# A change to a kernel

A Trainium2 kernel in raw Bass for eight cores. Each change is traced through the code before it is run; then its result is given, and at the end why.

## The inputs

From the reference program:

~~~python
D_MODEL = 1024
BATCH = 8
SEQ = 2048
DEPTH = 4
DEC_BATCH = 128
DEC_SEQ = 1
N_MIXERS = 2
EXPAND = 2
D_INNER = EXPAND * D_MODEL
A_EXPAND_RATIO = 128
A_HEADS = D_MODEL // A_EXPAND_RATIO
A_DK = A_EXPAND_RATIO
A_DV = D_INNER // A_HEADS
A_CHUNK = 64
B_CHUNK = 128
B_GROUPS = 8
B_DG = D_INNER // B_GROUPS
PLE_DIM = 256
N_A = (DEPTH + 1) // 2
N_B = DEPTH // 2
EPS = 1e-6
def setup_inputs(seed: int = 0) -> dict:
    key = jax.random.key(seed)
    ks = jax.random.split(key, 24)
    nrm = jax.random.normal
    f32 = jnp.float32
    return {
        "x_prompt": nrm(ks[0], (BATCH, SEQ, D_MODEL), f32),
        "x_sample": nrm(ks[1], (DEC_BATCH, DEC_SEQ, D_MODEL), f32),
        "state_hgrn": nrm(ks[2], (N_A, DEC_BATCH, A_HEADS, A_DK, A_DV), f32),
        "p_prompt": nrm(ks[3], (DEPTH, BATCH, SEQ, PLE_DIM), f32),
        "p_sample": nrm(ks[4], (DEPTH, DEC_BATCH, DEC_SEQ, PLE_DIM), f32),
        "norm_mix": 1.0 + 0.05 * nrm(ks[5], (DEPTH, D_MODEL), f32),
        "w_in_a": nrm(ks[6], (N_A, D_MODEL, 3 * D_INNER), f32) * D_MODEL ** -0.5,
        "lb_logits": nrm(ks[7], (N_A, A_HEADS * A_DK), f32),
        "gnorm_a": 1.0 + 0.05 * nrm(ks[8], (N_A, A_DV), f32),
        "w_out_a": nrm(ks[9], (N_A, D_INNER, D_MODEL), f32) * D_INNER ** -0.5,
        "w_in_b": nrm(ks[10], (N_B, D_MODEL, 3 * D_INNER), f32) * D_MODEL ** -0.5,
        "ln_v_g": 1.0 + 0.05 * nrm(ks[11], (N_B, D_INNER), f32),
        "ln_v_b": 0.02 * nrm(ks[12], (N_B, D_INNER), f32),
        "w_spatial": nrm(ks[13], (N_B, B_GROUPS, B_CHUNK, B_CHUNK), f32) * B_CHUNK ** -0.5,
        "b_spatial": 1.0 + 0.1 * nrm(ks[14], (N_B, B_GROUPS, B_CHUNK), f32),
        "w_out_b": nrm(ks[15], (N_B, D_INNER, D_MODEL), f32) * D_INNER ** -0.5,
        "norm_ple": 1.0 + 0.05 * nrm(ks[16], (DEPTH, D_MODEL), f32),
        "w_ple_gate": nrm(ks[17], (DEPTH, D_MODEL, D_MODEL), f32) * D_MODEL ** -0.5,
        "w_ple_proj": nrm(ks[18], (DEPTH, PLE_DIM, D_MODEL), f32) * PLE_DIM ** -0.5,
        "norm_final": 1.0 + 0.05 * nrm(ks[19], (D_MODEL,), f32),
    }
~~~

## The kernel

This version passes the check below. Parts that the changes do not touch are left out, as marked.

~~~python
from contextlib import ExitStack
import numpy as np
import concourse.bass as bass
import concourse.mybir as mybir
from concourse.bass_utils import run_bass_kernel_spmd
F32 = mybir.dt.float32
BF16 = mybir.dt.bfloat16
AF = mybir.ActivationFunctionType
ALU = mybir.AluOpType
NCORES = 8
NTOK = 2048
NS = 16
NT = NTOK + NS
EPS = 1e-6
PW = 1040
# ... lines 16 to 22 left out
def together(main, side):
    for k, st in enumerate(main):
        yield st
        yield from side.get(k, ())
def squares(u, kts):
    return [("nsq", u + (kt,)) for kt in kts]
# ... lines 29 to 52 left out
def both_norms(done, coming):
    side = end_of_norm(done)
# ... lines 55 to 57 left out
def ple_phase(i, p):
# ... lines 59 to 62 left out
    if p == 1:
        yield "out2", (i, p, 1)
# ... lines 65 to 76 left out
    yield from together([("ple", (i, p, 0, m)) for m in range(8)], side)
    if p == 1:
        yield "ple2", (i, p)
    yield from together([("ple", (i, p, 1, m)) for m in range(8)], both_norms(n0, n1))
# ... lines 81 to 87 left out
def mixer_a(i, p):
    def q_parts(n, b):
        c = (i, p, n)
        return [("qq", c + (b,)), ("qf", c + (b,)), ("qs", c + (b,)), ("qr", c + (b,)), ("qk", c + (b,))]
# ... lines 92 to 97 left out
    if p == 1:
# ... lines 99 to 101 left out
        yield "sprep", c0
    yield from qb[2:]
    outs = [("out", (i, p, 0, b, m)) for m in range(8) for b in range(2)]
    if p == 1:
        outs.append(("out2", (i, p, 0)))
    for h in range(8):
# ... lines 108 to 117 left out
        else:
            qa = [[st] for st in q_parts(h + 1, 0)]
            qb = [[st] for st in q_parts(h + 1, 1)]
# ... lines 121 to 134 left out
        if p == 1 and h > 0:
            seq += [("sfin", (i, p, h - 1)), ("tls", (i, p, h - 1))]
# ... lines 137 to 146 left out
        seq += [("rb", c + (1,)), ("tl", c + (0,))] + qa[4] + su[3] + qb[1] + [("ra", c + (3,))] + qb[2]
        if h >= 4 and not last:
            seq += out(1)
        seq += su[4] + so[1] + nv[0] + [("rb", c + (2,))] + qb[3] + su[5] + [("tp", c + (0,))] + nv[1] + su[6] + so[2] + [("rb", c + (3,)), ("tl", c + (1,))]
        seq += nv[2] + su[7] + qb[4]
        if p == 1 and not last:
            seq += [("q2", n), ("vz", n + (8,)), ("sprep", n)]
# ... lines 154 to 156 left out
    if p == 1:
        yield "sfin", (i, p, 7)
        yield "tls", (i, p, 7)
# ... lines 160 to 163 left out
def mixer_b(i, p):
# ... lines 165 to 184 left out
    if p == 1:
        outs.append(("out2", (i, p, 0)))
# ... lines 187 to 192 left out
    yield from together(uz(0) + uz(1), {0: [("bstat", (i, p))], 1: [("bln", (i, p, lt)) for lt in range(4)], 3: [("bln", (i, p, lt)) for lt in range(4, ntile(p))]})
    yield "w", (("wuz", i, p, 2), 0)
    for k in range(2, 16):
        for st in together(uz(k), {0: sp(k - 2)[0:1], 1: sp(k - 2)[1:]}):
            yield st
# ... lines 198 to 217 left out
ORDER = list(order())
def of(stage):
    return [a for st, a in ORDER if st == stage]
def build():
# ... lines 222 to 247 left out
    with es:
# ... lines 249 to 256 left out
        hT = sb("hT", [128, 8, PW])
# ... lines 258 to 263 left out
        C45 = sb("C45", [128, 2, 512])
        TG = [C45[:, 0, :], C45[:, 1, :]]
# ... lines 266 to 270 left out
        ring = [ps("pR%d" % t, [128, 512]) for t in range(4)]
# ... lines 272 to 337 left out
        def products():
            for st, a in ORDER:
                if st in ("qq", "qf", "q2", "vz", "out", "out2", "sprep", "su", "so", "bv", "uz2"):
                    yield (st,) + a
                elif st in ("ple", "ple2"):
                    yield ("g" + st,) + a
                    yield ("p" + st,) + a
                elif st == "uz":
                    yield ("u",) + a
                    yield ("z",) + a
                elif st == "bset" and a[2] == 1:
                    yield ("bc",) + a[:2] + (0,)
                    yield ("bc",) + a[:2] + (1,)
                elif st == "tps":
                    yield ("ts",) + a
                elif st == "nln":
# ... lines 354 to 358 left out
        s_e = [sem("bank%d_read" % t) for t in range(4)]
        def slot(key):
            return (R[key] - 1) % 4
        def read(key):
            return s_e[slot(key)], (R[key] - 1) // 4 + 1
        NRM = number(of("nln"))
        s_sq, s_add, s_rs, s_hn = sems("square", "squares_added", "rstd", "hn")
        PLE = number((st,) + a for st, a in ORDER if st in ("ple", "ple2"))
        s_h = sem("ple_added")
# ... lines 368 to 373 left out
        for key, t in of("w"):
# ... lines 375 to 378 left out
        def w_last(key):
# ... lines 380 to 384 left out
            if kind == "wo":
                return max(R["out", i, p, key[3], 1, key[4] * 4 + 3], R.get(("out2", i, p, key[3]), 0))
# ... lines 387 to 395 left out
        QB = number(of("qk"))
# ... lines 397 to 400 left out
        TR = number([(("k",) + a if st == "ktr" else ("og",) + a) for st, a in ORDER if st in ("ktr", "tp")])
# ... lines 402 to 406 left out
        OSS = number(x for st, a in ORDER for x in ([a[:3] + (2 * a[3],), a[:3] + (2 * a[3] + 1,)] if st == "rb" else [a + (8,)] if st == "sfin" else []))
        OG = number(x for st, a in ORDER for x in ([a] if st == "rb" else [a + (8,)] if st == "sfin" else []))
        TL = number(of("tl"))
        SU = number(of("su"))
        SO = number(of("so"))
        FS = number((st,) + a for st, a in ORDER if st in ("qf", "q2"))
# ... lines 413 to 434 left out
        BST = number(of("bstat"))
        LN = number(of("bln"))
        UZ = number((st,) + a for st, a in ORDER if st in ("uz", "uz2"))
        SP = number((st,) + a for st, a in ORDER if st in ("sp", "sps"))
# ... lines 439 to 449 left out
            def wait_ge(self, s, n):
                if n > self.past.get(s.num, 0):
                    self.h.wait_ge(s, n)
                    self.past[s.num] = n
# ... lines 454 to 456 left out
        def run(stages):
            for st, a in ORDER:
                if st in stages:
                    stages[st](*a)
        def cols(p, b):
            return 512 * b, 512
        def program_pe():
# ... lines 464 to 467 left out
            def bank(key):
                s, n = read(key)
                pe.wait_ge(s, n - 1)
                return ring[slot(key)]
# ... lines 472 to 479 left out
            def proj_q(st, off, i, p, h, b):
# ... lines 481 to 483 left out
                pp = bank((st, i, p, h, b))
# ... lines 485 to 573 left out
            def sprep(i, p, h):
                c = (i, p, h)
                pe.wait_ge(s_smp, 2 * SMP[c])
                pp = bank(("sprep",) + c)
# ... lines 578 to 607 left out
            def out2(i, p, g):
                if i % 2 == 0:
                    pe.wait_ge(*read(("ts", i, p, 4 * g + 3)))
                else:
                    pe.wait_ge(s_gs, SP["sps", i, p, 8 * g + 7])
                pp = bank(("out2", i, p, g))
# ... lines 614 to 620 left out
            def ple(i, p, b, m):
                key = ("wg", i, p, m // 4)
                w = wview(key, 512)
                wp = wview(("wp", i, p), 1024)
                w_ready(key)
                pp = bank(("gple", i, p, b, m))
                c0 = 512 * b
                for kt in range(8):
                    hn_ready("e", i, p, b, kt)
                    ins = mm(pp[:, :], lhsT=w[:, kt, (m % 4) * 128:(m % 4 + 1) * 128], rhs=hn[:, kt, c0:c0 + 512], start=(kt == 0), stop=(kt == 7))
                ins.then_inc(s_r, 1)
                w_ready(("wp", i, p))
                pe.wait_ge(d_p, 16 * (4 * p + i + 1))
                pp = bank(("pple", i, p, b, m))
                mm(pp[:, :], lhsT=wp[:, 0, m * 128:(m + 1) * 128], rhs=pTs[:, 0, c0:c0 + 512], start=True, stop=False)
                mm(pp[:, :], lhsT=wp[:, 1, m * 128:(m + 1) * 128], rhs=pTs[:, 1, c0:c0 + 512], start=False, stop=True).then_inc(s_r, 1)
            def ple2(i, p):
                wp = wview(("wp", i, p), 1024)
                hn_ready("e", i, p, 1)
                pp = bank(("gple2", i, p))
                for m in range(8):
                    w = wview(("wg", i, p, m // 4), 512)
                    for kt in range(8):
                        ins = mm(pp[:, 16 * m:16 * m + 16], lhsT=w[:, kt, (m % 4) * 128:(m % 4 + 1) * 128], rhs=hn[:, kt, 1024:1040], start=(kt == 0), stop=(kt == 7))
                ins.then_inc(s_r, 1)
                pp = bank(("pple2", i, p))
                for m in range(8):
                    for a in range(2):
                        ins = mm(pp[:, 16 * m:16 * m + 16], lhsT=wp[:, a, m * 128:(m + 1) * 128], rhs=pTs[:, a, 1024:1040], start=(a == 0), stop=(a == 1))
                ins.then_inc(s_r, 1)
# ... lines 651 to 697 left out
            run(dict(nln=nln, qq=qq, qf=qf, q2=q2, vz=vz, ktr=ktr, att=att, ra=ra, rb=rb, tp=tp, tps=tps, sprep=sprep, su=su, so=so, out=out, out2=out2,
                     ple=ple, ple2=ple2, bset=bset, bv=bv, uz=uz, uz2=uz2, sp=sp, sps=sps))
        def program_act():
            act = Q(nc.scalar)
            fn = nc.scalar.activation
            def done(key):
                act.wait_ge(*read(key))
            def nsq(kind, i, p, b, kt):
                n = NRM[kind, i, p, b]
                w = width(p, b)
                if kind == "e":
                    done(("out", i, p, 1, b, kt))
                    if w > 512:
                        done(("out2", i, p, 1))
                elif i == 0:
                    act.wait_ge(d_x[b][kt // 2], 16 * (p + 1))
                else:
                    act.wait_ge(s_h, PLE["ple", i - 1, p, b, kt])
                    if w > 512:
                        act.wait_ge(s_h, PLE["ple2", i - 1, p])
# ... lines 718 to 724 left out
                fn(out=t[:, 0:w], in_=hT[:, kt, 512 * b:512 * b + w], func=AF.Square).then_inc(s_sq, 1)
            def nln(kind, i, p, b):
# ... lines 727 to 732 left out
                fn(out=RS[:, 0:512], in_=ring[slot(key)][:, 0:512], func=AF.Ln, bias=EPS, scale=1.0).then_inc(s_e[slot(key)], 1)
                if w > 512:
                    k2 = ("n2",) + u
                    act.wait_ge(s_r, R[k2])
                    fn(out=RS[:, 512:528], in_=ring[slot(k2)][:, 0:16], func=AF.Ln, bias=EPS, scale=1.0).then_inc(s_e[slot(k2)], 1)
                    done(k2)
                done(key)
                fn(out=RS[:, 0:w], in_=RS[:, 0:w], func=AF.Exp, scale=-0.5).then_inc(s_rs, 1)
            def qq(i, p, h, b):
# ... lines 742 to 746 left out
                fn(out=xset(b)[0][:, :], in_=ring[slot(key)][:, :], func=AF.Silu).then_inc(s_e[slot(key)], 1)
            def qf(i, p, h, b):
# ... lines 749 to 758 left out
                fn(out=X[1][:, :], in_=ring[slot(key)][:, :], func=AF.Tanh, scale=0.5).then_inc(s_e[slot(key)], 1)
                done(key)
                j = i // 2
                fn(out=X[2][:, :], in_=X[1][:, :], func=AF.Identity, bias=lbv[:, 2, j, h:h + 1], scale=lbv[:, 1, j, h:h + 1]).then_inc(s_f, 1)
            def q2(i, p, h):
                c = (i, p, h)
                key = ("q2",) + c
                pp = ring[slot(key)]
                act.wait_ge(s_r, R[key])
                old = sample_before(c, 2)
                if old is not None:
                    act.wait_ge(*read(("su",) + old + (7,)))
                    act.wait_ge(s_qp, SMP[old])
                fn(out=qS[:, h % 2, :], in_=pp[:, 0:16], func=AF.Silu)
                if SMP[c] > 1:
                    act.wait_ge(s_f, FS[("q2",) + sample_before(c)])
                fn(out=tS[:, :], in_=pp[:, 16:32], func=AF.Tanh, scale=0.5).then_inc(s_e[slot(key)], 1)
                done(key)
                j = i // 2
                fn(out=fS[:, h % 2, :], in_=tS[:, :], func=AF.Identity, bias=lbv[:, 2, j, h:h + 1], scale=lbv[:, 1, j, h:h + 1]).then_inc(s_f, 1)
            def vz(i, p, h, lt):
# ... lines 780 to 782 left out
                if lt < 8:
                    if before(c) is not None:
                        act.wait_ge(s_og, OG[before(c) + (lt // 2,)])
                    fn(out=szh[:, lt, :], in_=ring[slot(key)][:, 256:512], func=AF.Silu).then_inc(s_e[slot(key)], 1)
                else:
                    if SMP[c] > 2:
                        act.wait_ge(s_og, OG[sample_before(c, 2) + (8,)])
                    fn(out=szs[:, h % 2, :], in_=ring[slot(key)][0:16, 256:512], func=AF.Silu).then_inc(s_e[slot(key)], 1)
# ... lines 791 to 796 left out
            def state_copy(c, t):
# ... lines 798 to 807 left out
                fn(out=Sb[:, t % NSB, :], in_=Sf[:, h % 2, :], func=AF.Copy, scale=mch[:, h % 2, t:t + 1]).then_inc(s_sb, 1)
            def state_end(c, t):
                i, p, h = c
                if t == 0 and p == 0:
                    act.wait_ge(d_sp[h % 2], 16 * (state_turn(c) - 1))
                if c + (t,) in SBN:
                    act.wait_ge(s_sb, SBN[c + (t,)])
                act.wait_ge(s_u, U[c + (t,)])
                fn(out=Sf[:, h % 2, :], in_=Sx[:, t % 2, :], func=AF.Copy, scale=lch[:, h % 2, t:t + 1]).then_inc(s_st, 1)
            def ra(i, p, h, j):
                c = (i, p, h)
                if j == 0 and p == 1:
                    state_copy(c, 0)
                for t in (2 * j, 2 * j + 1):
                    state_end(c, t)
                    if t < 7:
                        state_copy(c, t + 1)
            def rb(i, p, h, j):
                c = (i, p, h)
                act.wait_ge(s_o, RB[c + (j,)])
                if before(c) is not None:
                    act.wait_ge(s_tr, TR[("og",) + before(c) + (j // 2,)])
                    act.wait_ge(s_re, TL[before(c) + (j // 2,)] - 2)
                for e in range(2):
                    lt = 2 * j + e
                    fn(out=og[:, lt, :], in_=pO[:, 256 * e:256 * e + 256], func=AF.Square, scale=1.0 / 16.0, accum_out=ssq[:, h % 2, lt:lt + 1]).then_inc(s_ss, 1)
            def sfin(i, p, h):
                c = (i, p, h)
                done(("so",) + c + (3,))
                if SMP[c] > 1:
                    act.wait_ge(s_r, R[("ts",) + sample_before(c)])
                fn(out=ogs[:, :], in_=osb[:, :], func=AF.Square, scale=1.0 / 16.0, accum_out=ssq[0:16, h % 2, 8:9]).then_inc(s_ss, 1)
            def su(i, p, h, g):
                a = (i, p, h, g)
                n = SU[a]
                act.wait_ge(d_in[pair_tile(a)], 16 * pair_turn(a))
                if n > 4:
                    old = sus[n - 5]
                    act.wait_ge(s_r, R[("so",) + old[:3] + (old[3] // 2,)])
                s0 = (2 * g) % 8
                nc.scalar.copy(out=snb[:, s0:s0 + 2, :], in_=ssm[pair_tile(a)][:, :, :]).then_inc(s_sn, 1)
            def tp(i, p, h, q):
                c = (i, p, h)
                j = i // 2
                act.wait_ge(s_tr, TR[("og",) + c + (q,)])
                if i == 0 and p == 1:
                    act.wait_ge(d_y, 32)
                for e in range(2):
                    ins = fn(out=gT[:, 2 * h + e, q * 512:(q + 1) * 512], in_=pTr[:, e * 512:(e + 1) * 512], func=AF.Copy, scale=csb[:, C_GN + j * 2 + e:C_GN + j * 2 + e + 1])
                ins.then_inc(s_trd, 1)
            def tps(i, p, h):
                c = (i, p, h)
                j = i // 2
                key = ("ts",) + c
                act.wait_ge(s_r, R[key])
                pp = ring[slot(key)][:, 0:16].bitcast(BF16)
                for e in range(2):
                    ins = fn(out=gT[:, 2 * h + e, 1024:1040], in_=pp[:, 16 * e:16 * e + 16], func=AF.Copy, scale=csb[:, C_GN + j * 2 + e:C_GN + j * 2 + e + 1])
                ins.then_inc(s_e[slot(key)], 1)
            def gate(st, a, n):
                key = ("g" + st,) + a
# ... lines 869 to 875 stand in the diff
                gate("ple2", a, 128)
            def bv(i, p, vc, lt):
                key = ("bv", i, p, vc, lt)
                k = BV[key[1:]]
# ... lines 880 to 886 stand in the diff
                fn(out=t[0:M, :], in_=ring[slot(key)][0:M, :], func=AF.Gelu_apprx_tanh, accum_out=st1[0:M, lt, vc:vc + 1]).then_inc(s_e[slot(key)], 1)
                done(key)
                fn(out=junkB[0:M, :], in_=t[0:M, :], func=AF.Square, accum_out=st2[0:M, lt, vc:vc + 1]).then_inc(s_g2, 1)
            def uz(i, p, k, b):
                n = UZ["uz", i, p, k, b]
                ku, kz = ("u", i, p, k, b), ("z", i, p, k, b)
                tu, tz = (C[0], C[1]) if n % 2 == 0 else (C[2], C[3])
                act.wait_ge(s_r, R[ku])
                act.wait_ge(s_gz, n - 2)
                fn(out=tu[:, :], in_=ring[slot(ku)][:, :], func=AF.Gelu_apprx_tanh).then_inc(s_e[slot(ku)], 1)
                act.wait_ge(s_r, R[kz])
                fn(out=tz[:, :], in_=ring[slot(kz)][:, :], func=AF.Tanh, scale=0.5).then_inc(s_tz, 1)
            def uz2(i, p, k):
                n = UZ["uz2", i, p, k]
                key = ("uz2", i, p, k)
                tu, tz = (C[0], C[1]) if n % 2 == 0 else (C[2], C[3])
                act.wait_ge(s_r, R[key])
                act.wait_ge(s_gz, n - 2)
                fn(out=tu[:, 0:16], in_=ring[slot(key)][:, 0:16], func=AF.Gelu_apprx_tanh)
                fn(out=tz[:, 0:16], in_=ring[slot(key)][:, 16:32], func=AF.Tanh, scale=0.5).then_inc(s_tz, 1)
            nrm = of("nln")
            sus = of("su")
            act.wait_ge(s_setup, 1)
            fn(out=lbv[:, 0, 1, :], in_=lbv[:, 0, 1, :], func=AF.Sigmoid).then_inc(s_lb, 1)
            run(dict(nsq=nsq, nln=nln, qq=qq, qf=qf, q2=q2, vz=vz, ktr=ktr, ra=ra, rb=rb, sfin=sfin, su=su, tp=tp, tps=tps, ple=ple, ple2=ple2, bv=bv, uz=uz, uz2=uz2))
        def program_dve():
            dve = Q(nc.vector)
            tt = nc.vector.tensor_tensor
            stt = nc.vector.scalar_tensor_tensor
            ts = nc.vector.tensor_scalar
            cp = nc.vector.tensor_copy
            X_AX = mybir.AxisListType.X
            def done(key):
                dve.wait_ge(*read(key))
            def nsq(kind, i, p, b, kt):
                if kt < 4:
                    return
                n = NRM[kind, i, p, b]
                w = width(p, b)
                dve.wait_ge(s_sq, 8 * (n - 1) + kt + 1)
                dve.wait_ge(s_add, 7 * (n - 1) + kt - 1)
                tt(out=SQ[0][:, 0:w], in0=SQ[0][:, 0:w], in1=SQ[1 + kt % 2][:, 0:w], op=ALU.add).then_inc(s_add, 1)
            def nhn(kind, i, p, b, q):
                n = NRM[kind, i, p, b]
                w = width(p, b)
                wbase = {"m": C_NMIX + 8 * i, "e": C_NPLE + 8 * i, "f": C_NFIN}[kind]
                dst = yst if kind == "f" else hn
                dve.wait_ge(s_rs, n)
                for kt in (2 * q, 2 * q + 1):
                    stt(out=dst[:, kt, 512 * b:512 * b + w], in0=hT[:, kt, 512 * b:512 * b + w], scalar=csb[:, wbase + kt:wbase + kt + 1],
                        in1=RS[:, 0:w], op0=ALU.mult, op1=ALU.mult).then_inc(s_hn, 1)
            def qs(i, p, h, b):
                c = (i, p, h)
                n = QS[c + (b,)]
                X = xset(b)
                dve.wait_ge(s_f, FS[("qf",) + c + (b,)])
                dve.wait_ge(s_scan, n - 1)
                if h == 0 and b == 0:
                    nc.vector.memset(ssq[:, :, :], 1.0)
# ... lines 946 to 949 left out
                nc.vector.tensor_tensor_scan(out=X[1][:, :], data0=X[2][:, :], data1=d1[:, :], initial=0.0, op0=ALU.mult, op1=ALU.max).then_inc(s_scan, 1)
            def halves(t):
                return t[:, :].rearrange("p (c a t) -> p c a t", a=2, t=64)
            def qr(i, p, h, b):
# ... lines 954 to 966 left out
                tt(out=first, in0=first, in1=mi[:, b, :].unsqueeze(2).to_broadcast([128, 4, 64]), op=ALU.mult).then_inc(s_m2, 1)
                dve.wait_ge(s_m2, n)
                nc.vector.reciprocal(out=X[3][:, :], in_=X[1][:, :]).then_inc(s_rec, 1)
            def qk(i, p, h, b):
# ... lines 971 to 977 left out
                stt(out=ktil[:, 512 * b:512 * b + 512], in0=X[2][:, :], scalar=-1.0, in1=X[3][:, :], op0=ALU.add, op1=ALU.mult).then_inc(s_kk, 1)
            def q2(i, p, h):
# ... lines 980 to 983 left out
                if old is not None:
                    dve.wait_ge(s_r, R[("sprep",) + old])
                ts(out=kkS[:, h % 2, :], in0=fS[:, h % 2, :], scalar1=-1.0, scalar2=1.0, op0=ALU.mult, op1=ALU.add).then_inc(s_smp, 1)
                dve.wait_ge(s_smp, 2 * k - 1)
                if prev is not None:
                    dve.wait_ge(s_r, R[("sprep",) + prev])
                    dve.wait_ge(s_qp, k - 1)
                tt(out=qk16[:, :], in0=qS[:, h % 2, :], in1=kkS[:, h % 2, :], op=ALU.mult).then_inc(s_smp, 1)
                tt(out=qf16[:, :], in0=qS[:, h % 2, :], in1=fS[:, h % 2, :], op=ALU.mult).then_inc(s_qf, 1)
# ... lines 993 to 995 left out
                tt(out=Qp[:, :, :], in0=qf16[:, :].unsqueeze(2).to_broadcast([128, 16, 16]), in1=id16, op=ALU.mult).then_inc(s_qp, 1)
            def vz(i, p, h, lt):
# ... lines 998 to 1001 left out
                if lt < 8:
                    if prev is not None:
                        dve.wait_ge(s_o, RB[prev + (lt // 2,)])
                    cp(out=vh[:, lt, :], in_=ring[slot(key)][:, 0:256]).then_inc(s_vc, 1)
                else:
                    if SMP[c] > 1:
                        dve.wait_ge(s_r, R[("su",) + sample_before(c) + (7,)])
                        done(("so",) + sample_before(c) + (0,))
                    cp(out=vs[:, :], in_=ring[slot(key)][0:16, 0:256]).then_inc(s_vc, 1)
            def att(i, p, h, b):
# ... lines 1012 to 1015 left out
                tt(out=attm[:, 4 * b:4 * b + 4, :], in0=pAtt[:, :].rearrange("p (t c) -> p t c", c=128), in1=maskA.unsqueeze(1).to_broadcast([128, 4, 128]), op=ALU.mult).then_inc(s_am, 1)
            def ra(i, p, h, j):
# ... lines 1018 to 1020 left out
                for e in range(2):
# ... lines 1022 to 1029 left out
                    if t == 0 and p == 0:
                        ts(out=dst, in0=pd, scalar1=-1.0, scalar2=None, op0=ALU.mult).then_inc(s_u, 1)
                    else:
                        if t == 0:
                            dve.wait_ge(d_sl[h % 2], 16 * ((SMP[c] + 1) // 2))
                        stt(out=dst, in0=Sf[:, h % 2, :], scalar=mch[:, h % 2, t:t + 1], in1=pd, op0=ALU.mult, op1=ALU.subtract).then_inc(s_u, 1)
            def rb(i, p, h, j):
                c = (i, p, h)
                dve.wait_ge(s_ss, OSS[c + (2 * j + 1,)])
                done(("vz",) + c + (2 * j + 1,))
                tt(out=og[:, 2 * j:2 * j + 2, :], in0=pO[:, :].rearrange("p (t c) -> p t c", c=256), in1=szh[:, 2 * j:2 * j + 2, :], op=ALU.mult).then_inc(s_og, 1)
            def sprep(i, p, h):
                c = (i, p, h)
                key = ("sprep",) + c
                pp = ring[slot(key)]
                dve.wait_ge(s_r, R[key])
                dve.wait_ge(s_amk, SMP[c] - 1)
                cp(out=kkST[:, :], in_=pp[0:16, 0:128])
                if SMP[c] > 1:
                    done(("so",) + sample_before(c) + (0,))
                ts(out=qks[:, 0:1], in0=pp[0:16, 128:129], scalar1=1024.0, scalar2=None, op0=ALU.mult).then_inc(s_e[slot(key)], 1)
            def su(i, p, h, g):
                a = (i, p, h, g)
                key = ("su",) + a
                t = ssm[pair_tile(a)]
                dve.wait_ge(s_r, R[key])
                dve.wait_ge(s_sn, SU[a])
                for e in range(2):
                    s = 2 * g + e
                    ins = stt(out=t[:, e, :], in0=t[:, e, :], scalar=fS[:, h % 2, s:s + 1], in1=ring[slot(key)][:, 256 * e:256 * e + 256], op0=ALU.mult, op1=ALU.add)
                ins.then_inc(s_e[slot(key)], 1)
            def so(i, p, h, k):
                c = (i, p, h)
                key = ("so",) + c + (k,)
                pp = ring[slot(key)][0:16, 0:256]
                dve.wait_ge(s_r, R[key])
                if k == 0:
                    done(("sprep",) + c)
                    if SMP[c] > 1:
                        dve.wait_ge(s_og, OG[sample_before(c) + (8,)])
                    stt(out=osb[:, :], in0=vs[:, :], scalar=qks[:, 0:1], in1=pp, op0=ALU.mult, op1=ALU.add).then_inc(s_e[slot(key)], 1)
                else:
                    done(("so",) + c + (k - 1,))
                    tt(out=osb[:, :], in0=osb[:, :], in1=pp, op=ALU.add).then_inc(s_e[slot(key)], 1)
            def sfin(i, p, h):
                c = (i, p, h)
                dve.wait_ge(s_ss, OSS[c + (8,)])
                done(("vz",) + c + (8,))
                tt(out=ogs[:, :], in0=osb[:, :], in1=szs[:, h % 2, :], op=ALU.mult).then_inc(s_og, 1)
            def out(i, p, g, b, m):
                key = ("out", i, p, g, b, m)
                dve.wait_ge(s_r, R[key])
                if g == 1:
                    done(("out", i, p, 0, b, m))
                h_ = hT[:, m, 512 * b:512 * b + 512]
                tt(out=h_, in0=h_, in1=ring[slot(key)][:, :], op=ALU.add).then_inc(s_e[slot(key)], 1)
            def out2(i, p, g):
                key = ("out2", i, p, g)
                dve.wait_ge(s_r, R[key])
# ... lines 1089 to 1109 stand in the diff
                if part == 0:
                    dve.wait_ge(d_b[0], 16 * n)
                    nc.vector.memset(st1[:, :, :], 0.0)
                    nc.vector.memset(st2[:, :, :], 0.0)
                    tt(out=wsf, in0=wsf, in1=maskB.unsqueeze(1).to_broadcast([128, 8, 128]), op=ALU.mult).then_inc(s_b0, 1)
                    dve.wait_ge(s_b0, n)
                    cp(out=WmT[:, :, :], in_=wsf)
                elif part == 1:
                    for e in range(2):
                        key = ("bc", i, p, e)
                        dve.wait_ge(s_r, R[key])
                        ts(out=vo[1][:, 512 * e:512 * e + 512], in0=ring[slot(key)][:, :], scalar1=1024.0, scalar2=None, op0=ALU.mult).then_inc(s_e[slot(key)], 1)
                else:
                    done(("bc", i, p, 0))
                    done(("bc", i, p, 1))
                    dve.wait_ge(d_b[1], 16 * n)
                    dve.wait_ge(d_b[2], 16 * n)
                    for kt in range(16):
                        stt(out=Cc[:, kt, :], in0=Rr[:, kt // 2, :], scalar=csb[:, C_LNB + j * 16 + kt:C_LNB + j * 16 + kt + 1], in1=bsb[:, kt // 2, :], op0=ALU.mult, op1=ALU.add)
                    tt(out=Dg[:, :, :], in0=w00[:, :].unsqueeze(2).to_broadcast([16, 8, 16]),
                       in1=csb[0:16, C_ID:C_ID + 16].unsqueeze(1).to_broadcast([16, 8, 16]), op=ALU.mult).then_inc(s_bc, 1)
            def bv(i, p, vc, lt):
                key = ("bv", i, p, vc, lt)
                M = 128 if lt < 8 else 16
                t = TG[BV[key[1:]] % 2]
                done(key)
                if p == 1 and lt >= 7:
                    dve.wait_ge(s_bc, BL[i, p])
                    cp(out=vo[lt - 7][0:M, vc * 512:(vc + 1) * 512], in_=t[0:M, :])
                cp(out=vraw[0:M, lt, vc * 512:(vc + 1) * 512], in_=t[0:M, :]).then_inc(s_vr, 1)
            def bstat(i, p):
                nt = ntile(p)
                n = BST[i, p]
                dve.wait_ge(s_g2, BV[i, p, 3, nt - 1])
                nc.vector.tensor_reduce(out=mr[:, 0, 0:nt], in_=st1[:, 0:nt, :], axis=X_AX, op=ALU.add)
                nc.vector.tensor_reduce(out=mr[:, 1, 0:nt], in_=st2[:, 0:nt, :], axis=X_AX, op=ALU.add).then_inc(s_mt, 1)
                dve.wait_ge(s_mt, 3 * n - 2)
                ts(out=mr[:, 0:2, 0:nt], in0=mr[:, 0:2, 0:nt], scalar1=1.0 / 2048.0, scalar2=None, op0=ALU.mult).then_inc(s_mt, 1)
                dve.wait_ge(s_mt, 3 * n - 1)
                tt(out=mr[:, 2, 0:nt], in0=mr[:, 0, 0:nt], in1=mr[:, 0, 0:nt], op=ALU.mult).then_inc(s_mt, 1)
                dve.wait_ge(s_mt, 3 * n)
                tt(out=mr[:, 2, 0:nt], in0=mr[:, 1, 0:nt], in1=mr[:, 2, 0:nt], op=ALU.subtract).then_inc(s_mv, 1)
            def bln(i, p, lt):
                M = 128 if lt < 8 else 16
                dve.wait_ge(s_mp, 2 * BST[i, p])
                dve.wait_ge(s_vr, BV[i, p, 3, lt])
                v = vraw[0:M, lt, :]
                ts(out=v, in0=v, scalar1=mr[0:M, 0, lt:lt + 1], scalar2=mr[0:M, 3, lt:lt + 1], op0=ALU.subtract, op1=ALU.mult).then_inc(s_vn, 1)
            def cv(i, p, q):
                n = CV[i, p, q]
                cs = slice(512 * q, 512 * q + 512)
                dve.wait_ge(d_ln[0], 16 * n)
                dve.wait_ge(s_vr, BV[i, p, 3, 8])
                for oi in range(2):
                    M = 128 if oi == 0 else 16
                    v = vo[oi][0:M, cs]
                    stt(out=v, in0=v, scalar=mr[0:M, 0, 7 + oi:8 + oi], in1=lnr[0][0:M, :], op0=ALU.subtract, op1=ALU.mult).then_inc(s_cva, 1)
                dve.wait_ge(s_cva, 2 * n)
                dve.wait_ge(d_ln[1], 16 * n)
                for oi in range(2):
                    M = 128 if oi == 0 else 16
                    v = vo[oi][0:M, cs]
                    stt(out=v, in0=v, scalar=mr[0:M, 3, 7 + oi:8 + oi], in1=lnr[1][0:M, :], op0=ALU.mult, op1=ALU.add).then_inc(s_cvb, 1)
            def gate_uz(n, kz, off, c0, w, k, i, p):
# ... lines 1174 to 1176 left out
                stt(out=t, in0=t, scalar=1.0, in1=ring[slot(kz)][:, off:off + w], op0=ALU.add, op1=ALU.mult).then_inc(s_e[slot(kz)], 1)
                done(kz)
                if p == 1 and k == 8:
                    dve.wait_ge(d_cv, 128 * (i // 2 + 1))
                stt(out=gT[:, k, c0:c0 + w], in0=t, scalar=0.5, in1=tu[:, 0:w], op0=ALU.mult, op1=ALU.mult).then_inc(s_gz, 1)
            def uz(i, p, k, b):
                done(("u", i, p, k, b))
# ... lines 1184 to 1186 left out
            def sp(i, p, k, q):
                n = SP["sp", i, p, k, q]
                psp, tsp = (pAtt, pO)[q], TG[q]
# ... lines 1190 to 1193 left out
                stt(out=tsp.rearrange("p (t x) -> p t x", x=128), in0=psp[:, :].rearrange("p (t x) -> p t x", x=128),
                    scalar=csb[:, C_LNG + j * 16 + k:C_LNG + j * 16 + k + 1], in1=Cc[:, k, :].unsqueeze(1).to_broadcast([128, 4, 128]),
                    op0=ALU.mult, op1=ALU.add).then_inc(s_spe, 1)
                dve.wait_ge(s_spe, n)
                dve.wait_ge(s_gz, UZ["uz", i, p, k, q])
                g = gT[:, k, q * 512:(q + 1) * 512]
                tt(out=g, in0=tsp, in1=g, op=ALU.mult).then_inc(s_gs, 1)
            def sps(i, p, k):
                n = SP["sps", i, p, k]
                j = i // 2
                t = TG[0][:, 0:16]
                dve.wait_ge(s_sp, n)
                dve.wait_ge(s_gs, n - 1)
                stt(out=t, in0=pD[:, 0:16], scalar=csb[:, C_LNG + j * 16 + k:C_LNG + j * 16 + k + 1],
                    in1=Cc[:, k, 0:1].to_broadcast([128, 16]), op0=ALU.mult, op1=ALU.add).then_inc(s_spe, 1)
                dve.wait_ge(s_spe, n)
                dve.wait_ge(s_gz, UZ["uz2", i, p, k])
                g = gT[:, k, 1024:1040]
                tt(out=g, in0=t, in1=g, op=ALU.mult).then_inc(s_gs, 1)
            dve.wait_ge(d_c, 16)
            cp(out=identb[:, :], in_=ident_f).then_inc(s_cst, 1)
            nc.vector.memset(half[:, :], -0.5)
            nc.vector.memset(lbv[:, 0, 0, :], 0.0)
            tt(out=lbv[:, 0, 1, :], in0=csb[:, C_LBL + 8:C_LBL + 16], in1=csb[:, C_LBL:C_LBL + 8], op=ALU.subtract).then_inc(s_setup, 1)
            dve.wait_ge(s_lb, 1)
            ts(out=lbv[:, 1, :, :], in0=lbv[:, 0, :, :], scalar1=-0.5, scalar2=0.5, op0=ALU.mult, op1=ALU.add).then_inc(s_setup, 1)
            ts(out=lbv[:, 2, :, :], in0=lbv[:, 0, :, :], scalar1=0.5, scalar2=0.5, op0=ALU.mult, op1=ALU.add).then_inc(s_setup, 1)
            nc.vector.memset(pAtt[:, :], 0.0).then_inc(s_setup, 1)
            run(dict(nsq=nsq, nhn=nhn, qs=qs, qr=qr, qk=qk, q2=q2, vz=vz, att=att, ra=ra, rb=rb, sprep=sprep, su=su, so=so, sfin=sfin,
                     out=out, out2=out2, ple=ple, ple2=ple2, bset=bset, bv=bv, bstat=bstat, bln=bln, cv=cv, uz=uz, uz2=uz2, sp=sp, sps=sps))
        def program_pool():
            pool = Q(nc.gpsimd)
            tt = nc.gpsimd.tensor_tensor
            ts = nc.gpsimd.tensor_scalar
            def w(key, t):
                kind, i, p = key[:3]
                j = i // 2
                if W_BEFORE[key] is not None:
                    pool.wait_ge(s_r, w_last(W_BEFORE[key]))
                if kind == "wp":
                    n = 4 * p + i
                    if n:
                        last = ((i - 1) % 4, p if i else 0)
                        pool.wait_ge(s_r, w_last(("wp",) + last))
                    c0, nc_ = p * 1024, PW if p == 1 else 1024
                    nc.gpsimd.dma_start(out=pTs[:, :, 0:nc_], in_=pTd[i, :, :, c0:c0 + nc_]).then_inc(d_p, 16)
                src = {"wq": lambda: WAQF[j, key[3]], "wv": lambda: WAVZ[j, key[3]], "wo": lambda: WO[i, key[3], key[4]], "wp": lambda: WP[i],
                       "wg": lambda: WG[i, key[3]], "wbv": lambda: WBV[j, key[3]], "wuz": lambda: WBUZ[j, key[3]]}[kind]()
                nc.gpsimd.dma_start(out=wsl[t][:, :], in_=src.rearrange("p a c -> p (a c)")).then_inc(d_w[t], 16)
            def nsq(kind, i, p, b, kt):
                if kt == 0 or kt > 3:
                    return
                n = NRM[kind, i, p, b]
                w_ = width(p, b)
                pool.wait_ge(s_sq, 8 * (n - 1) + kt + 1)
                pool.wait_ge(s_add, 7 * (n - 1) + kt - 1)
                tt(out=SQ[0][:, 0:w_], in0=SQ[0][:, 0:w_], in1=SQ[1 + kt % 2][:, 0:w_], op=ALU.add).then_inc(s_add, 1)
            def qk(i, p, h, b):
                c = (i, p, h)
                n = QB[c + (b,)]
                X = xset(b)
                pool.wait_ge(s_m2, QR[c + (b,)])
                pool.wait_ge(*read(("qq",) + c + (b,)))
# ... lines 1257 to 1262 stand in the diff
                if SMP[c] > 1:
                    pool.wait_ge(s_r, R[("su",) + sample_before(c) + (7,)])
                tt(out=Am, in0=kkST[:, :].unsqueeze(1).to_broadcast([16, 16, 128]), in1=csb[0:16, C_ID:C_ID + 16].unsqueeze(2).to_broadcast([16, 16, 128]), op=ALU.mult).then_inc(s_amk, 1)
            def tl(i, p, h, q):
                c = (i, p, h)
                n = TL[c + (q,)]
                r = rr[:, 4 * q:4 * q + 4]
                pool.wait_ge(s_ss, OSS[c + (4 * q + 3,)])
                pool.wait_ge(s_on, n - 1)
                ts(out=r, in0=ssq[:, h % 2, 4 * q:4 * q + 4], scalar1=EPS, scalar2=None, op0=ALU.add).then_inc(s_re, 1)
                pool.wait_ge(s_re, n)
                tt(out=r, in0=r, in1=half[:, 0:4], op=ALU.pow).then_inc(s_rp, 1)
                pool.wait_ge(s_rp, n)
                pool.wait_ge(s_og, OG[c + (2 * q + 1,)])
                o = og[:, 4 * q:4 * q + 4, :]
                tt(out=o, in0=o, in1=r.unsqueeze(2).to_broadcast([128, 4, 256]), op=ALU.mult).then_inc(s_on, 1)
            def tls(i, p, h):
                c = (i, p, h)
                n = SMP[c]
                r = rr[0:16, 8:9]
                pool.wait_ge(s_ss, OSS[c + (8,)])
                pool.wait_ge(s_og, OG[c + (8,)])
                pool.wait_ge(s_ons, n - 1)
                ts(out=r, in0=ssq[0:16, h % 2, 8:9], scalar1=EPS, scalar2=None, op0=ALU.add).then_inc(s_res, 1)
                pool.wait_ge(s_res, 2 * n - 1)
                tt(out=r, in0=r, in1=half[0:16, 0:1], op=ALU.pow).then_inc(s_res, 1)
                pool.wait_ge(s_res, 2 * n)
                ts(out=ogs[:, :], in0=ogs[:, :], scalar1=r, scalar2=None, op0=ALU.mult).then_inc(s_ons, 1)
            def bstat(i, p):
                n = BST[i, p]
                nt = ntile(p)
                pool.wait_ge(s_mv, n)
                ts(out=mr[:, 2, 0:nt], in0=mr[:, 2, 0:nt], scalar1=EPS, scalar2=None, op0=ALU.add).then_inc(s_mp, 1)
# ... lines 1296 to 1302 stand in the diff
                if p == 1:
                    sp.wait_ge(s_hn, 8 * NRM["f", 4, 0, k])
                w = width(p, k)
                for q in range(4):
                    nc.sync.dma_start(out=hT[:, 2 * q:2 * q + 2, 512 * k:512 * k + w], in_=xT[:, 2 * q:2 * q + 2, 1024 * p + 512 * k:1024 * p + 512 * k + w]).then_inc(d_x[k][q], 16)
            def nhn(kind, i, p, b, q):
                if kind != "f" or q != 3:
                    return
                w = width(p, b)
                sp.wait_ge(s_hn, 8 * NRM[kind, i, p, b])
                nc.sync.dma_start(out=yT[:, :, 1024 * p + 512 * b:1024 * p + 512 * b + w], in_=yst[:, :, 512 * b:512 * b + w]).then_inc(d_y, 16)
            def pair_load(n):
                i, p, h, g = sus[n - 1]
                t, turn = pair_tile(sus[n - 1]), pair_turn(sus[n - 1])
                sp.wait_ge(d_so[t], 16 * (turn - 1))
                nc.sync.dma_start(out=ssm[t][:, :, :], in_=st_in[i // 2, h, :, 2 * g:2 * g + 2, :]).then_inc(d_in[t], 16)
            def stl(i, p):
                n = SU[i, p, 0, 0]
                if i:
                    sp.wait_ge(s_hn, 8 * NRM["m", i, p, 0])
                for e in range(NSM - 1):
                    pair_load(n + e)
            def q2(i, p, h):
                c = (i, p, h)
                if i and h == 0:
                    sp.wait_ge(s_hn, 8 * NRM["m", i, p, 0])
                sp.wait_ge(d_sp[h % 2], 16 * (state_turn(c) - 1))
                nc.sync.dma_start(out=Sf[:, h % 2, :], in_=sp_out[i // 2, h, :, :]).then_inc(d_sl[h % 2], 16)
            def ra(i, p, h, j):
                if j == 3:
                    sp.wait_ge(s_st, U[i, p, h, 7])
                    nc.sync.dma_start(out=sp_out[i // 2, h, :, :], in_=Sf[:, h % 2, :]).then_inc(d_sp[h % 2], 16)
            def su(i, p, h, g):
                a = (i, p, h, g)
                n = SU[a]
                if n + NSM - 1 <= len(sus) and sus[n + NSM - 2][0] == i:
                    pair_load(n + NSM - 1)
                sp.wait_ge(*read(("su",) + a))
                t = pair_tile(a)
                nc.sync.dma_start(out=ss_out[i // 2, h, :, 2 * g:2 * g + 2, :], in_=ssm[t][:, :, :]).then_inc(d_so[t], 16)
            def bld(i, p):
                j = i // 2
                n = BL[i, p]
                sp.wait_ge(s_r, R["gple", i - 1, p, 0, 0])
                for t in range(2):
                    sp.wait_ge(d_sp[t], 16 * state_turn((i - 1, p, 6 + t)))
                if p == 1:
                    last = SU[i - 1, 1, 7, 7]
                    for t in range(NSM):
                        sp.wait_ge(d_so[t], 16 * max(pair_turn(a) for a in sus if SU[a] <= last and pair_tile(a) == t))
                nc.sync.dma_start(out=wsf, in_=wspT[j, :, :, :]).then_inc(d_b[0], 16)
                nc.sync.dma_start(out=vo[0][:, 1024:2048], in_=bspr[j, :].partition_broadcast(128)).then_inc(d_b[1], 16)
                nc.sync.dma_start(out=w00[:, :], in_=w00r[j, :].partition_broadcast(16)).then_inc(d_b[2], 16)
            def rows(n):
                i, p, q = cvs_[n - 1]
                cs = slice(512 * q, 512 * q + 512)
                nc.sync.dma_start(out=lnr[0], in_=lnraw[i // 2, 0, cs].partition_broadcast(128)).then_inc(d_ln[0], 16)
                nc.sync.dma_start(out=lnr[1], in_=lnraw[i // 2, 1, cs].partition_broadcast(128)).then_inc(d_ln[1], 16)
            def bstat(i, p):
                if p == 1:
# ... lines 1363 to 1383 left out
            run(dict(x=x, nhn=nhn, stl=stl, q2=q2, ra=ra, su=su, bld=bld, bstat=bstat, cv=cv, final=final))
# ... lines 1385 to 1390 left out
def _prep(inputs):
# ... lines 1392 to 1427 left out
    shared = dict(cst=cst, lnraw=lnraw, wspT=wspT, bspr=bspr, w00r=w00r, WAQF=WAQF, WAVZ=WAVZ, WO=WO, WBV=WBV, WBUZ=WBUZ, WG=WG, WP=WP)
    xp = f(inputs["x_prompt"]); xs = f(inputs["x_sample"])
    pp = f(inputs["p_prompt"]); psm = f(inputs["p_sample"])
    st = f(inputs["state_hgrn"])
    maps = []
    for c in range(NCORES):
# ... lines 1434 to 1437 left out
        sti = f(st[:, 16 * c:16 * c + 16].transpose(0, 2, 3, 1, 4))
        m = dict(shared)
        m.update(xT=xT, pT=pT, st_in=sti)
# ... lines 1441 to 1466 left out
~~~

## The check

Each version is built for the chip and then run in the instruction-level simulator with its race detector on. The run must end, and the outputs must be finite and agree with the reference within bounds. A version can fail by a data race, a semaphore race, a deadlock, NaN or inf, wrong values, a read of memory that it has not written, or a refusal by the build. The simulator fills memory that was never written with NaN and refuses most reads of bytes that still belong to an earlier tile. The race detector takes semaphore waits and drains, with what follows from them, as order. Queue order serves between TensorE's matmuls and transposes, except in the row-tile case below; on another engine it does not order a compute instruction's write after an earlier compute instruction's read, whatever the distance. It also counts as data races, when nothing orders them, two engines on one PSUM bank and 32-partition quadrant, reads included; two matmuls from different row tiles of one tiling mode into one bank and quadrant; and two Pool instructions in which different Q7 cores both read or both write the same 16 partitions, the cores being counted from each operand's start partition. A wait on an engine's compute instruction covers its earlier compute instructions. Most reads of SBUF or PSUM bytes last written under another tensor's name are refused, padding included.

## Change 1, to the kernel above

~~~diff
--- before.py
+++ after.py
@@ -869,7 +869,7 @@
                 k = PLE[(st,) + a]
                 act.wait_ge(s_r, R[key])
                 act.wait_ge(s_h, k - 2)
-                fn(out=TG[k % 2][:, 0:n], in_=ring[slot(key)][:, 0:n], func=AF.Tanh, scale=0.5).then_inc(s_e[slot(key)], 1)
+                fn(out=TG[k % 2][:, 0:n], in_=ring[slot(key)][:, 0:n], func=AF.Sigmoid).then_inc(s_e[slot(key)], 1)
             def ple(*a):
                 gate("ple", a, 512)
             def ple2(*a):
@@ -880,7 +880,7 @@
                 M = 128 if lt < 8 else 16
                 t = TG[k % 2]
                 act.wait_ge(s_r, R[key])
-                act.wait_ge(s_h, PLE["ple2", i - 1, p] if p == 1 else PLE["ple", i - 1, p, 1, 7])
+                act.wait_ge(s_h, PLE["ple", i - 1, p, 1, 7])
                 act.wait_ge(s_b0, BL[i, p])
                 act.wait_ge(s_vr, k - 2)
                 act.wait_ge(s_g2, k - 1)
@@ -1089,21 +1089,16 @@
                 if g == 1:
                     done(("out2", i, p, 0))
                 tt(out=hT[:, :, 1024:1040], in0=hT[:, :, 1024:1040], in1=ring[slot(key)][:, 0:128].rearrange("p (m s) -> p m s", s=16), op=ALU.add).then_inc(s_e[slot(key)], 1)
-            def gated(st, a, n, h_):
+            def gated(st, a, n):
                 kg, kp = ("g" + st,) + a, ("p" + st,) + a
-                k = PLE[(st,) + a]
-                t = TG[k % 2][:, 0:n]
+                t = TG[PLE[(st,) + a] % 2][:, 0:n]
                 done(kg)
                 dve.wait_ge(s_r, R[kp])
-                stt(out=t, in0=t, scalar=1.0, in1=ring[slot(kp)][:, 0:n], op0=ALU.add, op1=ALU.mult).then_inc(s_e[slot(kp)], 1)
-                done(kp)
-                if st == "ple2":
-                    t = t.rearrange("p (m s) -> p m s", s=16)
-                stt(out=h_, in0=t, scalar=0.5, in1=h_, op0=ALU.mult, op1=ALU.add).then_inc(s_h, 1)
+                tt(out=t, in0=t, in1=ring[slot(kp)][:, 0:n], op=ALU.mult).then_inc(s_e[slot(kp)], 1)
             def ple(i, p, b, m):
-                gated("ple", (i, p, b, m), 512, hT[:, m, 512 * b:512 * b + 512])
+                gated("ple", (i, p, b, m), 512)
             def ple2(i, p):
-                gated("ple2", (i, p), 128, hT[:, :, 1024:1040])
+                gated("ple2", (i, p), 128)
             def bset(i, p, part):
                 j = i // 2
                 n = BL[i, p]
@@ -1257,6 +1252,20 @@
                 if before(c) is not None:
                     pool.wait_ge(s_o, RB[before(c) + (2 * b + 1,)])
                 tt(out=qtil[:, 512 * b:512 * b + 512], in0=X[0][:, :], in1=X[1][:, :], op=ALU.mult).then_inc(s_qt, 1)
+            def gated(st, a, t, h_):
+                pool.wait_ge(*read(("p" + st,) + a))
+                pool.wait_ge(s_h, PLE[(st,) + a] - 1)
+                if st == "ple2":
+                    pool.wait_ge(*read(("out2", a[0], a[1], 1)))
+                else:
+                    pool.wait_ge(*read(("out", a[0], a[1], 1) + a[2:]))
+                tt(out=h_, in0=h_, in1=t, op=ALU.add).then_inc(s_h, 1)
+            def ple(i, p, b, m):
+                a = (i, p, b, m)
+                gated("ple", a, TG[PLE[("ple",) + a] % 2], hT[:, m, 512 * b:512 * b + 512])
+            def ple2(i, p):
+                t = TG[PLE["ple2", i, p] % 2][:, 0:128].rearrange("p (m s) -> p m s", s=16)
+                gated("ple2", (i, p), t, hT[:, :, 1024:1040])
             def sprep(i, p, h):
                 c = (i, p, h)
                 pool.wait_ge(*read(("sprep",) + c))
@@ -1296,7 +1305,7 @@
                 pool.wait_ge(s_mp, 2 * n - 1)
                 tt(out=mr[:, 3, 0:nt], in0=mr[:, 2, 0:nt], in1=half[:, 0:nt], op=ALU.pow).then_inc(s_mp, 1)
             pool.wait_ge(s_setup, 4)
-            run(dict(w=w, nsq=nsq, qk=qk, sprep=sprep, tl=tl, tls=tls, bstat=bstat))
+            run(dict(w=w, nsq=nsq, ple=ple, ple2=ple2, qk=qk, sprep=sprep, tl=tl, tls=tls, bstat=bstat))
         def program_sp():
             sp = Q(nc.sync)
             def x(p, k):
~~~

### Trace

1. The diff, hunk by hunk.
 - ACT `gate`: `Tanh, scale=0.5` becomes `Sigmoid`, into `TG[k % 2]` from the gate's ring bank.
 - ACT `bv`: the p == 1 wait on `PLE["ple2", i - 1, p]` becomes `PLE["ple", i - 1, p, 1, 7]`.
 - DVE `gated`: two `stt` become one `tt` multiply in place on TG; `done(kp)` and the `s_h` increment leave DVE.
 - Pool gains `gated`, `ple`, `ple2`: an add of TG into `hT`, incrementing `s_h`.
 - Pool's `run` dictionary gains `ple` and `ple2`.

2. Arithmetic. The old result was 0.5·(tanh(x/2)+1)·p added to h. Since sigmoid(x) = 0.5·(1+tanh(x/2)), the new product sigmoid(x)·p carries the same value, and Pool adds it with no factor. `AF.Sigmoid` already appears on `lbv`. The values agree.

3. Legality. DVE's `tt` has one PSUM input (`ring[slot(kp)]`) and one SBUF input. Pool's add takes `hT` and TG, both SBUF, and no PSUM operand, as the Trainium skill's PSUM page requires of GpSimd. For `ple2`, `hT[:, :, 1024:1040]` is [128, 8, 16], and TG[0:128] rearranged with s=16 is [128, 8, 16]. For `ple` both are [128, 512]. All start at partition 0, so every Q7 core keeps its own 16 partitions from one instruction to the next.

4. Keys. For `ple`, `("out", a[0], a[1], 1) + a[2:]` gives `("out", i, p, 1, b, m)`, the form used in DVE `out`. For `ple2` the key is `("out2", i, p, 1)`, yielded when p == 1, the only case where `ple2` exists. `("pple", ...)` and `("pple2", ...)` come from `products()`. All resolve.

5. TG reuse, first trips. k=1: ACT writes TG[1] and increments s_e of the gate bank; DVE's `done(kg)` passes, it multiplies, and increments s_e of the product bank. Pool waits for that read and s_h ≥ 0, adds, and s_h becomes 1. k=2 uses TG[0], and Pool needs s_h ≥ 1. k=3 writes TG[1] again: ACT's `act.wait_ge(s_h, k - 2)` needs 1, which now means Pool's read is complete. DVE's in-place write at k=3 follows ACT through `done(kg)`. A middle trip repeats this, and at the p=1 boundary, local numbers 8 → 9 (`ple2`) → 10, the parity chain continues. No TG overwrite is loose here.

6. Is `s_h` still a sound counter? Only Pool increments it, and `pool.wait_ge(s_h, PLE[...] - 1)` orders each increment after the previous one. PLE numbers follow ORDER, the order Pool runs. The s_e waits on Pool are monotonic per bank: PE's `bank` waits n − 1 before refilling, so increments n and n+1 cannot swap. No semaphore race follows.

7. `hT` read before Pool writes it. The "e" norm's `nhn` on DVE reads `hT[:, kt, block]` and increments `s_hn`. PE's `ple` calls `hn_ready("e", i, p, b, kt)` for all eight kt before the gate product is finished, and that reaches Pool through `s_r`, DVE and the product bank's read. The ACT squares of `hT` precede `s_rs`, hence `nhn`. For `ple2`, PE calls `hn_ready("e", i, p, 1)`; the helper's body is left out, yet its matmuls read all eight kt of `hn` at 1024:1040, so it has to cover them. Pool also waits on the `out` or `out2` read, covering DVE's earlier writes of the same columns.

8. `hT` read after Pool writes it. ACT `nsq` for the next norm waits `PLE["ple", i - 1, p, b, kt]` and, for w > 512, `PLE["ple2", i - 1, p]`. DVE `nhn` waits `s_rs`, which follows all eight squares, so it is after Pool's adds for its block. Could DVE `out` of layer i, formerly on the same engine as the add, now run early? It waits for the PE product, which needs `hn`, which needs that norm of the same block. It is behind Pool. SP's reload at p == 1 waits `8 * NRM["f", 4, 0, k]`, behind the final norm, whose squares wait on layer 3's `s_h`. Closed as well.

9. The `bv` wait. At p=1 `ple2` comes before the eight b=1 stages, so `ple2` has local number 9 and (1, 7) has 17. The new wait is the stronger one, and it covers Pool's last reads of both TG buffers before `bv` writes TG. At p=0 it is unchanged. `sp` and `sps` write TG after `bv`. Any use of C45 in `mixer_a` would go through left-out lines; the printed `s_h` keeps its meaning of "TG read and hT written".

10. Removed waits. DVE loses `done(kp)`, which protected its second `stt` and also counted as covering earlier DVE work. The second instruction has gone. Later DVE instructions still wait on PE products (`dve.wait_ge(s_r, R[kp])`), and PE waited for ring reads by DVE four products back; `nhn` waits on `s_rs`, and `bset` has `d_b`, `s_b0` and its own `done` lines. DVE's t has no DVE reader left. No printed line needed the removed wait for something else.

11. Deadlock: can Pool's new blocking starve weight loads? Pool also issues every `w`. A cycle could come from a `w` that PE's `ple` or an earlier PE stage uses lying behind that `ple` in ORDER, or from a `w` waiting on a product that follows a Pool `ple` queued behind it. The yields of `w` within `ple_phase` are left out. Pool already blocked at ORDER positions in `nsq`, `qk` and `tl`, but that does not prove this point. The printed `yield "w", (("wuz", i, p, 2), 0)` stands after uz(0) and uz(1) and before uz(2), as a load placed between last use and next use would. ACT itself would stick if squares came before their `ple`, since `nsq` waits for an `s_h` that needs its own earlier gate; so Pool's `nsq` follows its `ple`. The printed lines show no cycle.

12. Weighing. No race, wrong value or illegal operand is found. The riskiest new access is Pool's add into `hT` beside DVE's `nhn` reads and `out` updates; `hn_ready` in PE's `ple`, the product-bank wait, and ACT's `s_h` waits in `nsq` close it. What remains is a cycle through the unseen positions of the `w` stages. The forecast is a pass.

Verdict before the run: it passes the check (chance of passing: 83 in 100).

### Result

The version passed the check. It also gave the right result on a Trainium2 chip.

## Why change 1 passed

A near version failed with a data race:

~~~text
RaceCondition: Single-core race (core 0)
WRITE(C45) without proper synchronization with prior op READ(C45) which is Pool instruction #499, but this WRITE is only synchronized with Pool instructions through #498.
Prior Instruction I-33826 :  PL TensorTensor out=[dt.float32@hT_set+7792:[[8320, 128], [1, 512]]] in=[dt.float32@hT_set+7792:[[8320, 128], [1, 512]], dt.float32@C45_set+512:[[1024, 128], [1, 512]]] op=AluOpType.add  update:S[ple_added]++1
[cut]
~~~

From that version to this one:

~~~diff
--- before.py
+++ after.py
@@ -881,5 +881,5 @@
                 t = TG[k % 2]
                 act.wait_ge(s_r, R[key])
-                act.wait_ge(s_h, PLE["ple2", i - 1, p] if p == 1 else PLE["ple", i - 1, p, 1, 7])
+                act.wait_ge(s_h, PLE["ple", i - 1, p, 1, 7])
                 act.wait_ge(s_b0, BL[i, p])
                 act.wait_ge(s_vr, k - 2)
~~~

The change moves the last read of `TG[k % 2]` from DVE to Pool, and ACT's `bv` writes TG next. At p == 1, `ple2` is yielded between the two blocks, so in its layer it has number 9 and `("ple", i - 1, p, 1, 7)` has 17. The old `PLE["ple2", i - 1, p]` wait counts none of the eight later Pool adds. ACT's own `gate` waits on `k - 2` reach number 15 of them, and the message says that the write is ordered after Pool #498, so the add reported open is #499 alone. `act.wait_ge(s_h, PLE["ple", i - 1, p, 1, 7])` counts the last.

The near version differs only there. Its unordered read is at `hT_set+7792` = 7·1040 + 512, so m = 7, b = 1: the last `ple`. `C45_set+512` is `TG[1]`, fitting an odd number, hence p == 1 (a p == 0 layer ends on an even one, given pass 0 first). The writer is cut from the message, but with pass 0 first the odd last numbers are 81 and 115 (layers 0 and 2), so a mixer B layer follows, and the one line that differs is the wait of its `bv`.

In the kernel before the change the same weak wait stood, but DVE read TG. There `s_b0` comes from a DVE instruction likely queued after the `ple` ones (stage order partly left out), and a wait on an engine's compute instruction covers its earlier compute instructions. That DVE wait does not cover Pool's read.

Deciding rule, from the check: a write needs a wait reaching the earlier read on another engine.

The trace in hindsight. Step 9 decided it: numbers 9 and 17 recount correctly, and the new wait covers Pool's last TG reads. Step 12, though, names Pool's add into `hT` as the riskiest access, while the near version's race is on C45; and step 10 lists the waits gone from DVE without saying that DVE's order had also covered `bv`. Steps 7, 9 and 11 touch left-out lines (`hn_ready`, other uses of C45, positions of `w`). The passing run settles step 11's cycle doubt and step 9's doubt over C45 for the simulator, and the right result on the chip is separately reported.

To carry over. When the last read of a shared buffer moves to another engine, recheck every later writer of that buffer: a wait whose count stops short may have held only because other waits on the old engine covered the read.
